# A change to a kernel

A Trainium2 kernel in raw Bass. Each change is traced through the code before it is run; then its result is given, and at the end why.

## The inputs

From the reference program:

~~~python
D_MODEL = 1024
BATCH = 1
SEQ = 1024
DEPTH = 1
PLE_DIM = 256
D_POOL = D_MODEL // 2
POOL_WINDOWS = (2, 4, 8, 16)
N_POOL_GROUPS = len(POOL_WINDOWS)
POOL_GROUP_DIM = D_POOL // N_POOL_GROUPS
SB_HEADS = 8
SB_HEAD_DIM = 64
D_SB = SB_HEADS * SB_HEAD_DIM
Q_BLOCK = 128
D_FF = ((8 * D_MODEL // 3 + 255) // 256) * 256
D_IN = D_POOL + 3 * D_SB + 2 * D_MODEL
RMS_EPS = 1e-6
ML_H = 4
ML_HD = D_MODEL // 8
ML_W = ML_H * ML_HD
ML_CONV = 4
ML_CHUNK = 64
ATT_H = 8
ATT_KV = 2
ATT_HD = 64
ATT_W = ATT_H * ATT_HD
WINDOW = 128
ATT_BLOCK = WINDOW
ROPE_THETA = 10000.0
MIX_W = ML_W + ATT_W
IN_COLS = 4 * ML_W + 2 * ML_H + ATT_W + 2 * ATT_KV * ATT_HD
D_FF_2 = 2816
FFN_CONV = 3
N_MOD = 6
_drawn_inputs = setup_inputs
def setup_inputs(seed=0):
    out = dict(first_inputs(seed))
    for name, value in second_inputs(seed + 1).items():
        if name != "x":
            out[name + "_2"] = value
    return out
def setup_inputs(seed=0):
    import zlib
    import numpy as np
    out = dict(_drawn_inputs(seed))
    spreads = {}
    factors = {'norm_mix': 4.479,
     'pool_scale': 6.354,
     'norm_ffn': 4.471,
     'norm_ple': 200.0,
     'norm_final': 2.759,
     'pre_mix_g_2': 3.991,
     'ml_conv_b_2': 64.0,
     'ml_i_b_2': 200.0,
     'ml_norm_g_2': 24.983,
     'attn_sinks_2': 51.912,
     'attn_norm_g_2': 15.416,
     'post_mix_g_2': 10.343,
     'pre_ffn_g_2': 2.919,
     'ffn_conv_b_2': 7.697,
     'post_ffn_g_2': 11.192}
    for name, (base, spread) in spreads.items():
        noise = np.random.default_rng([zlib.crc32(name.encode()), seed]).standard_normal(out[name].shape)
        drawn = base * np.exp(spread * noise) if base else spread * noise
        out[name] = __import__('jax').numpy.asarray(drawn.astype(out[name].dtype))
    for name, factor in factors.items():
        out[name] = (out[name] * factor).astype(out[name].dtype)
    return out
~~~

## The kernel

This version passes the check below. Parts that the changes do not touch are left out, as marked.

~~~python
from contextlib import ExitStack
import numpy as np
import concourse.bass as bass
from concourse import mybir
F32 = mybir.dt.float32
F32R = mybir.dt.float32r
BF16 = mybir.dt.bfloat16
ACT = mybir.ActivationFunctionType
ALU = mybir.AluOpType
AX = mybir.AxisListType
P = 128
T = 1024
D = 1024
KD = D // P
NB = T // P
HALF = 512
NH = T // HALF
EPS = 1e-6
# ... lines 19 to 26 left out
AT_H, AT_KV, AT_DIM = 8, 2, 64
# ... lines 28 to 33 left out
    at = 0
# ... lines 35 to 49 left out
def constants():
# ... lines 51 to 55 left out
    put("ones", np.ones((P, P), np.float32))
    k2 = np.arange(2 * P)[None, :]
    masks = np.where(j >= p, NEG, 0.0).astype(np.float32)
    half = AT_DIM // 2
# ... lines 60 to 70 left out
    inv = (np.float32(10000.0) ** (-np.arange(half, dtype=np.float32) / np.float32(half))).astype(np.float32)
    ang = (np.arange(T, dtype=np.float32)[None, :] * inv[:, None]).astype(np.float32).astype(np.float64)
# ... lines 73 to 75 left out
SHARED = {name: place for place, names in {
    "sigmoids": ("fail", "beta"),
    "weights": ("weight_hi", "y_part"),
    "weight_lows": ("weight_lo", "y"),
    "yb_low": ("yb_lo",),
    "rope_in": ("v_at", "v_at_raw"),
    "y_scaled": ("y_first", "y_scaled2", "end_norm"),
    "gate_sig": ("c_silu", "emb", "pg_sig", "silu", "g_sig", "gelu"),
    "vg_out": ("vg_raw",),
    "prob": ("prob_t_a", "sink_exp", "o_scale"),
    "mixed_hi": ("ya_hi", "pl_hi"),
    "ffn_hi": ("p_hi", "hid_hi", "ffn_in"),
    "ml_act": ("ml_inv", "num_sq", "inter_out", "k_tok", "d"),
# ... lines 89 to 91 left out
    "modulation": ("ada", "mod", "gain"),
    "gating_v": ("gate", "gate_scaled", "up", "pg", "pg_emb", "g_a", "g_b"),
    "ml_small": ("ml_ss_scaled", "ml_scale", "ml_den"),
    "at_small": ("o_den", "row_max", "at_max", "sink", "neg_max", "prob_t", "o_tok", "o_normed", "o_out"),
    "u_steps": ("u_sum", "u_mean", "u_zero", "u", "u_centred", "pooled"),
# ... lines 97 to 103 stand in the diff
    def __init__(self, nc, stack, known):
        self.nc, self.stack, self.known = nc, stack, known
        self.sems, self.value = {}, {}
        self.at = {}
# ... lines 108 to 113 left out
    def of(self, name, key, by=1):
        place, sem = self.sem(name)
        self.value[place] += by
        assert (name, key) not in self.at, (name, key)
        self.at[name, key] = self.value[place]
        return sem, by
class Await:
    def __init__(self, signals, engine):
        self.signals, self.engine, self.past = signals, engine, {}
    def wait_ge(self, name, key):
        place, sem = self.signals.sem(name)
        known = self.signals.known
        value = known[name, key] if known else 1
        if self.past.get(place, 0) < value:
            self.past[place] = value
            self.engine.wait_ge(sem, value)
    def own(self, name):
        place, sem = self.signals.sem(name)
        value = self.signals.value[place]
        if self.past.get(place, 0) < value:
            self.past[place] = value
            self.engine.wait_ge(sem, value)
class Pairs:
    def __init__(self, mem):
        self.mem, self.n, self.place, self.emptied = mem, 0, {}, [()] * 4
    def take(self, use, emptied):
        i = self.n % 4
        self.n += 1
        self.place[use] = i
        before, self.emptied[i] = self.emptied[i], emptied
        return before
    def begin(self, n, emptied):
        self.n, self.emptied = n, list(emptied)
    def whole(self, use):
        i = self.place[use]
        return self.mem[:, 2 * i:2 * i + 2, :].rearrange("p a b -> p (a b)")
    def half(self, use, n):
        return self.mem[:, 2 * self.place[use] + n, :]
# ... lines 152 to 155 left out
        for part in range(3):
# ... lines 157 to 197 left out
        for g, par, before in ((1, 0, False), (1, 0, True), (1, 1, False), (1, 1, True), (0, 0, False), (0, 1, False)):
# ... lines 199 to 201 left out
CHUNKS = mixing_chunks()
# ... lines 203 to 206 left out
    return max(i for i, (j, par, g, before, _, first, _) in enumerate(CHUNKS) if fits(j, par, g, first // 4))
def quad_where(fits):
    return max(q for q, (j, par, g, _) in enumerate(QUADS) if fits(j, par, g))
# ... lines 210 to 212 left out
def two_blocks(nc, io, known=None):
    with ExitStack() as ctx:
        S = Signals(nc, ctx, known)
# ... lines 216 to 224 left out
        mod = sb("mod", [P, 6 * KD])
        gain = sb("gain", [P, 4 * KD])
        w_raw = sb("w_raw", [P, 2, 1024])
        w_hi = sb("w_hi", [P, 2, 1024], F32R)
        w_lo = sb("w_lo", [P, 2, 1024], F32R)
        tmp = sb("tmp_mem", [P, 2, T])
        norm_row = sb("norm_row", [P, T])
        h_hi = sb("h_hi", [P, KD, T], F32R)
        h_lo = sb("h_lo", [P, KD, T], F32R)
        eps_col = sb("eps_col", [P, 2])
        psum = ctx.enter_context(nc.psum_tensor("psum_mem", [P, 8, HALF], F32))
        pairs = Pairs(psum)
        first = ExitStack()
# ... lines 238 to 305 left out
        at = ExitStack()
# ... lines 307 to 334 left out
        BESIDE = (GATES,) + tuple(range(16))
        def steps_beside(at_step):
            return 3 if at_step < NB else 2
# ... lines 338 to 345 stand in the diff
        with ExitStack() as xs:
            next_row = sb_in(xs, "next_row", [P, T])
            x_mid = sb_in(xs, "x_mid", [P, KD, T])
            plain_back = sb_in(xs, "plain_row_back", [P, T])
        with ExitStack() as ff:
            ffn_in = [sb_in(ff, f"ffn_conv_in{i}", [P, FP + T]) for i in range(2)]
# ... lines 352 to 362 left out
        def const(name, n=P, rows=P):
            return consts[0:rows, CONST[name]:CONST[name] + n]
        def vec(name, i=0, n=1):
            return vecs[:, VEC[name] + i:VEC[name] + i + n]
        def half_of(n):
            return slice(n * HALF, (n + 1) * HALF)
        def head_rows(par):
            return slice(64 * par, 64 * par + 64)
        def block_of(b):
            return slice(b * P, (b + 1) * P)
# ... lines 373 to 376 left out
        unit_end = {}
# ... lines 378 to 383 left out
        def tensor(e):
            w = Await(S, e)
            taken = [0]
            def take(name):
                n = taken[0]
                assert units[n][0] == name, (n, units[n][0], name)
                taken[0] = n + 1
                return n
            def h_rhs(stage, ks=range(KD), low=lambda k: "h_lo"):
                return [(h_hi[:, k, :], h_lo[:, k, :], (("h_hi", (stage, k)), (low(k), (stage, k)))) for k in ks]
            def keep_clock(out, n):
                for _ in range(n):
                    e.matmul(out[:, 0:P], const("ones"), const("ident"), start=True, stop=True, skip_group_check=True)
            def project(use, n, rhs, emptied, blocks=range(KD), beside=0):
# ... lines 398 to 401 left out
                for at, b in enumerate(blocks):
                    high, low = w_hi[:, i, block_of(b)], w_lo[:, i, block_of(b)]
                    x_high, x_low, events = rhs[at]
                    for event in events:
                        w.wait_ge(*event)
                    for part, (wt, x) in enumerate(((high, x_high), (high, x_low), (low, x_high))):
                        w.wait_ge("w_lo" if part == 2 else "w_hi", n)
                        for half in range(NH):
                            made = e.matmul(pairs.half(use, half), wt, x[:, half_of(half)],
                                            start=at == 0 and part == 0, stop=at == len(rhs) - 1 and part == 2,
                                            skip_group_check=True)
# ... lines 413 to 416 left out
            def one(name, use, rhs, emptied, blocks=range(KD)):
                for _ in project(use, take(name), rhs, emptied, blocks):
                    pass
            def two(names, uses, rhs, emptied, beside=0):
                steps = [project(use, take(name), rhs, until, beside=beside if use is uses[0] else 0)
                         for name, use, until in zip(names, uses, emptied)]
                for _ in range(KD - TAIL):
                    for s in steps:
                        next(s)
                for s in steps:
                    for _ in s:
                        pass
            def sum_partitions(stage, row, emptied, event=None, beside=0):
                use = ("sum", stage)
                for before in pairs.take(use, emptied):
                    w.wait_ge(*before)
                keep_clock(pairs.half(use, 0), beside)
                if event:
                    w.wait_ge(*event)
                for half in range(NH):
                    e.matmul(pairs.half(use, half), const("ones"), row[:, half_of(half)], start=True, stop=True,
                             skip_group_check=True).then_inc(*S.of("sum", (stage, half)))
# ... lines 439 to 456 left out
            def qkv_steps(j):
                for part in range(3):
                    n = take("w_qkv")
                    i = n % 2
                    for half in range(NH):
# ... lines 462 to 467 left out
                        for k in range(KD):
                            high, low = w_hi[:, i, block_of(k)], w_lo[:, i, block_of(k)]
# ... lines 470 to 472 left out
                            made = e.matmul(out, low, h_hi[:, k, cols], start=False, stop=k == KD - 1,
                                            skip_group_check=True)
# ... lines 475 to 482 left out
            def score(i):
                j, par, g, before, n, first, blocks = CHUNKS[i]
# ... lines 485 to 703 left out
            def attend_mix(n, g, filler):
# ... lines 705 to 707 left out
                for hp in range(HG // 2):
# ... lines 709 to 725 left out
                    for hh in range(2):
                        h = g * HG + 2 * hp + hh
                        for kb in kbs:
                            vb = (k0 // P + kb) * P + g * AT_DIM
                            made = e.matmul(bank(4)[:, h * AT_DIM:(h + 1) * AT_DIM],
                                            prob_t[hp][:, hh * 2 * P + kb * P:hh * 2 * P + (kb + 1) * P],
                                            v_at[:, vb:vb + AT_DIM], start=kb == 0, stop=kb == kbs[-1],
                                            skip_group_check=True)
# ... lines 734 to 748 left out
            steps = [(n, g) for n in range(NB) for g in range(AT_KV)]
# ... lines 750 to 829 left out
            def chunk_out(c):
# ... lines 831 to 835 left out
                for h in range(ML_H):
                    made = turn(bank(5)[:, block_of(h)], h_norm[c % 2][:, h, :])
                made.then_inc(*S.of("h_turned", c))
            order = (4, 5, 6, 7, 0, 1, 2, 3)
            rhs_out = [(h_hi[:, k, :], h_lo[:, k, :],
                        (("h_hi", ("ml", 7)), ("h_lo_g", ("ml", 7))) if k < 4 else
                        (("h_hi", ("back", k - 4)), ("h_lo", ("back", k - 4)))) for k in order]
# ... lines 843 to 853 left out
            rows_out = [project(("out2", m), take("w_out2"), rhs_out, (("y_scaled", m),), order) for m in range(2)]
            for _ in range(4):
                next(rows_out[0])
            chunk_out(NB - 1)
            for _ in range(4):
                next(rows_out[1])
# ... lines 860 to 892 stand in the diff
                cols = half_of(half)
                if half == 1:
                    w.wait_ge("inv_m", ("ffn2", 0))
                    keep_clock(bank(SUM_BANK), CLOCK_END)
                w.wait_ge("row_g", ("ffn2", 6, half))
                e.matmul(bank(SUM_BANK), const("ones"), norm_row[:, cols], start=True, stop=False, skip_group_check=True)
                w.wait_ge("square", ("ffn2", 7, half))
                e.matmul(bank(SUM_BANK), const("ones"), tmp[:, 0, cols], start=False, stop=True,
                         skip_group_check=True).then_inc(*S.of("sum", ("ffn2", half)))
            for i in range(4):
                for event in pairs.take(("end", i), ()):
                    w.wait_ge(*event)
            rhs_end = hidden("b", N_GROUPS - 1, hid_hi_b, hid_lo_b)
            ends = [take("w_down2") for _ in range(2)]
            for half in range(NH):
                for m in range(KD):
                    n, at = ends[m // 4], half * KD + m
                    i = n % 2
                    if at >= END_BANKS:
                        w.wait_ge("y_add", (N_GROUPS - 1, (at - END_BANKS) % KD, (at - END_BANKS) // KD))
                    for k, (x_high, x_low, events) in enumerate(rhs_end):
                        b = (m % 4) * FFN_GROUP + k
                        for event in events:
                            w.wait_ge(*event)
                        high, low = w_hi[:, i, block_of(b)], w_lo[:, i, block_of(b)]
                        for part, (wt, x) in enumerate(((high, x_high), (high, x_low), (low, x_high))):
                            w.wait_ge("w_lo" if part == 2 else "w_hi", n)
                            made = e.matmul(end_bank(half, m), wt, x[:, half_of(half)], start=k == 0 and part == 0,
                                            stop=k == FFN_GROUP - 1 and part == 2, skip_group_check=True)
# ... lines 922 to 927 left out
        def added(stage, k):
            return ("row_v" if k >= KD - 2 or stage == "a" else "row_g"), (stage, k)
        def scalar(e):
# ... lines 931 to 941 left out
            def unit():
                taken[0] += 1
                ahead(1)
            def logarithms():
                e.preload_act_table_set("natural_log_exp_and_others")
            def square(stage, k, out, in_, scale=1.0):
                e.activation(out, in_, ACT.Square, bias=0.0, scale=scale).then_inc(*S.of("square", (stage, k)))
            def inverse(stage, row, t, sums=None, eps=0):
                logarithms()
                for half in range(NH):
                    cols = half_of(half)
                    r = row[:, cols]
                    w.wait_ge("sum", (stage, half) if sums is None else (stage, sums, half))
                    e.activation(r, pairs.half(("sum", stage), half), ACT.Ln, bias=eps_col[:, eps:eps + 1],
                                 scale=1.0 / D).then_inc(*S.of("inv", (stage, half, "ln")))
                    w.own("inv")
                    e.activation(r, r, ACT.Exp, bias=0.0, scale=-0.5).then_inc(*S.of("inv", (stage, half, "exp")))
                    w.own("inv")
                    e.activation(t[:, cols], r, ACT.Square, bias=0.0,
                                 scale=(0.5 / D) ** 0.5).then_inc(*S.of("inv", (stage, half, "square")))
# ... lines 962 to 1016 left out
            for i in range(len(CHUNKS) + MIX_AFTER + 5):
# ... lines 1018 to 1035 left out
                if 0 <= i - 2 < len(CHUNKS):
                    t = i - 2
                    n, blocks, q = CHUNKS[t][4], CHUNKS[t][6], t // 4
# ... lines 1039 to 1313 left out
            steps = [(n, g) for n in range(NB) for g in range(AT_KV)]
# ... lines 1315 to 1394 left out
            for c in range(NB):
# ... lines 1396 to 1409 left out
                if c == EARLY:
                    for _ in filler:
                        pass
                    ahead(2)
                    attention_back(0)
                if c in OPENED:
# ... lines 1416 to 1420 left out
                    logarithms()
# ... lines 1422 to 1431 left out
            chunk_out(NB - 1)
            w.wait_ge("state", (7, 3))
            w.wait_ge("h_lo_g", ("ml", 7))
# ... lines 1435 to 1478 stand in the diff
                    for i in range(g * FFN_GROUP, (g + 1) * FFN_GROUP):
# ... lines 1480 to 1486 stand in the diff
                            if n == 0:
                                s = tmp[:, i % 2, :]
                                w.wait_ge("ffn_conv", (i, 0))
# ... lines 1490 to 1493 left out
                        e.copy(hid_hi_b[g % 2][:, i % FFN_GROUP, :], tmp[:, i % 2, :]).then_inc(
                            *S.of("hid_hi", ("b", i)))
                if g > 0:
                    for half in range(2):
                        unit()
# ... lines 1499 to 1505 stand in the diff
                w.wait_ge("y_add", (N_GROUPS - 1, m, half))
                if half == 0 and m in (1, 2):
                    w.wait_ge("hid_lo", ("b", KF - 3 + m))
                elif m >= 3:
                    w.wait_ge("row_g", ("ffn2", m - 2, half))
                e.activation(norm_row[:, cols] if m == 0 else tmp[:, (m - 1) % 2, cols], y[:, m, cols], ACT.Square,
                             bias=0.0, scale=1.0).then_inc(*S.of("square", ("ffn2", m, half)))
            def end_inverse(half):
                r = norm_row[:, half_of(half)]
                w.wait_ge("sum", ("ffn2", half))
                e.activation(r, bank(SUM_BANK), ACT.Ln, bias=eps_col[:, 0:1],
                             scale=1.0 / D).then_inc(*S.of("inv", ("ffn2", half, "ln")))
                w.own("inv")
                e.activation(r, r, ACT.Exp, bias=0.0, scale=-0.5).then_inc(*S.of("inv", ("ffn2", half, "exp")))
                w.own("inv")
                e.activation(tmp[:, 1, half_of(half)], r, ACT.Square, bias=0.0,
                             scale=(0.5 / D) ** 0.5).then_inc(*S.of("inv", ("ffn2", half, "square")))
            def end_norm(half):
                w.wait_ge("inv_v", ("ffn2", half))
                w.wait_ge("y_add", (N_GROUPS - 1, KD - 1, half))
                e.copy(bank(NORM_BANKS[half]), norm_row[:, half_of(half)]).then_inc(*S.of("end_norm", half))
            def end_gain(half, m):
                w.own("square")
                e.activation(y[:, m, half_of(half)], y[:, m, half_of(half)], ACT.Copy, bias=0.0,
                             scale=gain[:, 3 * KD + m:3 * KD + m + 1]).then_inc(*S.of("y_scaled2", (m, half)))
            logarithms()
# ... lines 1532 to 1547 left out
        def vector(e):
            w = Await(S, e)
            def inverse(stage, row, t, eps=EPS):
                for half in range(NH):
                    cols, v = half_of(half), pairs.half(("sum", stage), half)
                    w.wait_ge("inv", (stage, half, "square"))
                    e.scalar_tensor_tensor(out=t[:, cols], in0=v, scalar=D * eps, in1=t[:, cols], op0=ALU.add,
                                           op1=ALU.mult).then_inc(*S.of("inv_m", (stage, half)))
                    w.own("inv_m")
                    e.scalar_tensor_tensor(out=row[:, cols], in0=t[:, cols], scalar=1.5, in1=row[:, cols],
                                           op0=ALU.subtract, op1=ALU.mult,
                                           reverse0=True).then_inc(*S.of("inv_v", (stage, half)))
            def add_square(stage, k, row, t):
                w.wait_ge("square", (stage, k))
                if stage != "a":
                    w.wait_ge(*added(stage, k - 1))
                elif k == 1:
                    w.wait_ge("square", (stage, 0))
                else:
                    w.own("row_v")
                e.tensor_tensor(row, row, t, ALU.add).then_inc(*S.of("row_v", (stage, k)))
# ... lines 1569 to 1823 left out
                e.tensor_tensor(mod[:, cols], pairs.whole(("mod", part))[:, 0:KD], vec("b_ada", part * KD, KD),
                                ALU.add).then_inc(*S.of("mod", part))
# ... lines 1826 to 1912 left out
            def normed_to_h(stage, x, row, gains, shifts):
                def low(k):
                    w.wait_ge("h_hi", (stage, k))
                    e.scalar_tensor_tensor(out=h_lo[:, k, :], in0=tmp[:, k % 2, :], scalar=shifts(k),
                                           in1=h_hi[:, k, :].bitcast(F32), op0=ALU.add,
                                           op1=ALU.subtract).then_inc(*S.of("h_lo", (stage, k)))
                w.own("inv_v")
                for k in range(KD):
                    if k >= 2:
                        w.own("h_lo")
                    e.scalar_tensor_tensor(out=tmp[:, k % 2, :], in0=x[:, k, :], scalar=gains(k), in1=row[:, :],
                                           op0=ALU.mult, op1=ALU.mult).then_inc(*S.of("normed", (stage, k)))
                    if k > 0:
                        low(k - 1)
                low(KD - 1)
# ... lines 1928 to 2095 left out
            steps = [(n, g) for n in range(NB) for g in range(AT_KV)]
# ... lines 2097 to 2202 left out
            def attention_back(j):
                w.wait_ge("h_hi", ("back", j))
                e.tensor_tensor(h_lo[:, 4 + j, :], tmp[:, j % 2, :], h_hi[:, 4 + j, :].bitcast(F32),
                                ALU.subtract).then_inc(*S.of("h_lo", ("back", j)))
# ... lines 2207 to 2231 left out
            w.wait_ge("h_hi", ("ml", 7))
            w.wait_ge("h_lo_g", ("ml", 7))
            for m in range(KD):
# ... lines 2235 to 2263 stand in the diff
                e.memset(ffn_in[n][:, 0:FP], 0.0).then_inc(*S.of("ffn_zero", n))
            w.own("ffn_zero")
            for g in range(N_GROUPS + 1):
                if g < N_GROUPS:
                    for i in range(g * FFN_GROUP, (g + 1) * FFN_GROUP):
                        s = tmp[:, i % 2, :]
                        for n, (c, dst) in enumerate(((i, s), (KF + i, ffn_value[:, :]))):
                            w.wait_ge("ffn_in", (i, n))
                            if n == 0:
                                if i >= 2:
# ... lines 2274 to 2280 stand in the diff
                                 vec("ffn_conv_b", c), "ffn_conv", (i, n))
                        w.wait_ge("gelu", i)
                        w.own("ffn_conv")
# ... lines 2284 to 2287 left out
                        e.tensor_tensor(hid_lo_b[g % 2][:, i % FFN_GROUP, :], s,
                                        hid_hi_b[g % 2][:, i % FFN_GROUP, :].bitcast(F32),
                                        ALU.subtract).then_inc(*S.of("hid_lo", ("b", i)))
                if 1 < g < N_GROUPS:
                    for m in range(KD):
                        w.wait_ge("full", ("w_down2", g - 1, m))
                        w.wait_ge("y_first", (0, m))
                        w.own("y_add")
                        e.tensor_tensor(y[:, m, :], y[:, m, :], pairs.whole(("w_down2", g - 1, m)),
                                        ALU.add).then_inc(*S.of("y_add", (g - 1, m)))
            def end_add(half, m):
                cols = half_of(half)
                w.wait_ge("full", ("w_down2", N_GROUPS - 1, m, half))
                w.own("y_add")
                e.tensor_tensor(y[:, m, cols], y[:, m, cols], end_bank(half, m),
                                ALU.add).then_inc(*S.of("y_add", (N_GROUPS - 1, m, half)))
            def end_inverse(half):
                t, r = tmp[:, 1, half_of(half)], norm_row[:, half_of(half)]
                w.wait_ge("inv", ("ffn2", half, "square"))
                e.scalar_tensor_tensor(out=t, in0=bank(SUM_BANK), scalar=D * EPS, in1=t, op0=ALU.add,
                                       op1=ALU.mult).then_inc(*S.of("inv_m", ("ffn2", half)))
                w.own("inv_m")
                e.scalar_tensor_tensor(out=r, in0=t, scalar=1.5, in1=r, op0=ALU.subtract, op1=ALU.mult,
                                       reverse0=True).then_inc(*S.of("inv_v", ("ffn2", half)))
# ... lines 2312 to 2336 left out
        def gpsimd(e):
# ... lines 2338 to 2349 left out
            def unit():
                taken[0] += 1
                ahead(1)
            def add_square(stage, k, row, t):
                w.wait_ge("square", (stage, k))
                w.wait_ge(*(("square", (stage, 0)) if k == 1 else added(stage, k - 1)))
                e.tensor_tensor(row, row, t, ALU.add).then_inc(*S.of("row_g", (stage, k)))
# ... lines 2357 to 2499 left out
            def chunk_out(c):
                w.wait_ge("h_hi", ("ml", c))
                e.tensor_tensor(h_lo[:, 0:ML_H, block_of(c)], h_norm[c % 2][:, :, :],
                                h_hi[:, 0:ML_H, block_of(c)].bitcast(F32),
                                ALU.subtract).then_inc(*S.of("h_lo_g", ("ml", c)))
            def early_out(h):
                w.wait_ge("h_hi", ("early", h))
                e.tensor_tensor(h_lo[:, h, 0:EARLY * P], q_ml[h][:, 0:EARLY * P],
                                h_hi[:, h, 0:EARLY * P].bitcast(F32),
                                ALU.subtract).then_inc(*S.of("h_lo_g", ("early", h)))
            chunk_scores(0)
            for c in range(NB):
# ... lines 2512 to 2520 left out
                    chunk_out(c - 1)
                if c == EARLY + 1:
                    for h in range(ML_H):
# ... lines 2524 to 2547 stand in the diff
                if g < N_GROUPS:
                    for i in range(g * FFN_GROUP, (g + 1) * FFN_GROUP):
                        if i > 0:
# ... lines 2551 to 2555 left out
            for half in range(NH):
                cols = half_of(half)
                for m in range(1, KD - 1):
                    w.wait_ge("square", ("ffn2", m, half))
                    if m > 1:
                        w.own("row_g")
                    else:
                        w.wait_ge("square", ("ffn2", 0, half))
                    e.tensor_tensor(norm_row[:, cols], norm_row[:, cols], tmp[:, (m - 1) % 2, cols],
                                    ALU.add).then_inc(*S.of("row_g", ("ffn2", m, half)))
            for half in range(NH):
                cols = half_of(half)
                w.wait_ge("inv_v", ("ffn2", half))
                for k in END_POOL[half]:
                    w.wait_ge("y_scaled2", (k, half))
                    e.tensor_tensor(y[:, k, cols], y[:, k, cols], norm_row[:, cols],
                                    ALU.mult).then_inc(*S.of("y_normed_g", ("x_out_g", k, half)))
                    w.wait_ge(f"in_x{k}", "last")
                    w.own("y_normed_g")
                    e.tensor_tensor(x_last[:, k, cols], x_last[:, k, cols], y[:, k, cols],
                                    ALU.add).then_inc(*S.of("x_out_g", (k, half)))
        def sync(e):
# ... lines 2578 to 2587 left out
            def unit(n=1):
                taken[0] += n
                ahead(1)
# ... lines 2591 to 2737 left out
            def attention_back(j):
                if j >= 2:
                    w.wait_ge("h_hi", ("back", j - 2))
                    w.wait_ge("h_lo", ("back", j - 2))
# ... lines 2742 to 2759 left out
            w.wait_ge("h_lo", ("back", 3))
            e.dma_start(plain_back[:, :], io["row_park"]).then_inc(*S.of("in_row", 0, 16))
            for m in range(KD):
                unit()
                for k in range(2 * m, min(2 * m + 2, KD)):
                    e.dma_start(x_mid[:, k, :], io["x_park"][k]).then_inc(*S.of(f"in_x{k}", "mid", 16))
# ... lines 2766 to 2772 stand in the diff
                    for i in range(g * FFN_GROUP, (g + 1) * FFN_GROUP):
                        if i > 0:
                            unit()
# ... lines 2776 to 2779 left out
            for k in range(KD):
                w.wait_ge(f"parked{k}", "mid")
            w.wait_ge("full", ("w_down2", N_GROUPS - 2, KD - 1))
            w.wait_ge("hid_lo", ("b", KF - 1 - FFN_GROUP))
            for k in range(KD):
                e.dma_start(x_last[:, k, :], io["x_park"][k]).then_inc(*S.of(f"in_x{k}", "last", 16))
            for half in range(NH):
                for k in range(KD):
                    w.wait_ge("x_out_g" if k in END_POOL[half] else "x_out", (k, half))
                    e.dma_start(io["out"][k][:, half_of(half)],
                                x_last[:, k, half_of(half)]).then_inc(*S.of("out", (k, half), 16))
# ... lines 2791 to 2798 left out
def stripes(w, first=0, last=None, k=KD, m=1):
    w = w[:, first:last]
# ... lines 2801 to 2833 left out
    for name, key in (("norm_mix", "norm_mix"), ("norm_ffn", "norm_ffn"), ("norm_ple", "norm_ple"),
                      ("norm_final", "norm_final"), ("pool_scale", "pool_scale"), ("pre_mix_g", "pre_mix_g_2"),
                      ("ml_conv_w", "ml_conv_w_2"), ("ml_conv_b", "ml_conv_b_2"), ("ml_norm_g", "ml_norm_g_2"),
                      ("attn_norm_g", "attn_norm_g_2"), ("post_mix_g", "post_mix_g_2"),
                      ("pre_ffn_g", "pre_ffn_g_2"), ("ffn_conv_w", "ffn_conv_w_2"), ("ffn_conv_b", "ffn_conv_b_2"),
                      ("post_ffn_g", "post_ffn_g_2"), ("b_ada", "b_ada_2"), ("c", "c_2")):
# ... lines 2840 to 2865 left out
~~~

## The check

Each version is built for the chip and then run in the instruction-level simulator with its race detector on. The run must end, and the outputs must be finite and agree with the reference within bounds. A version can fail by a data race, a semaphore race, a deadlock, NaN or inf, wrong values, a read of memory that it has not written, or a refusal by the build. The simulator fills memory that was never written with NaN and refuses most reads of bytes that still belong to an earlier tile.

## Change 1, to the kernel above

~~~diff
--- before.py
+++ after.py
@@ -97,7 +97,7 @@
     "branches": ("by_a", "by_b", "merged"),
     "rotated": ("rot_sin", "q_at", "k_both"),
     "tap": ("conv_zero", "ffn_zero", "conv", "ffn_conv", "ffn_prod", "early_gated", "h_early"),
-    "normed_sum": ("y_normed", "x_final", "y_add"),
+    "normed_sum": ("norm_copy", "y_normed", "x_final", "y_add"),
     "normed_sum_g": ("y_normed_g", "x_mid_g", "x_out_g"),
 }.items() for name in names}
 class Signals:
@@ -338,8 +338,11 @@
         STEPS_FIRST, STEPS_BETWEEN, STEPS_CHUNK = 4, 8, 4
         OPENED = (2, 2, 4, 5)
         GATED_FROM = OPENED
-        CLOCK_VALUES, CLOCK_NORM, CLOCK_CHUNK, CLOCK_SQUARE, CLOCK_END = 5, 38, (11, 18, 24), 15, 11
+        CLOCK_VALUES, CLOCK_NORM, CLOCK_CHUNK, CLOCK_END = 5, 38, (11, 18, 24), 11
         EARLY = 5
+        MID_POOL = (2, 5, 7)
+        def summed(k):
+            return "x_mid_g" if k in MID_POOL else "x_mid"
         FP = FFN_CONV - 1
         ys = ExitStack()
         y = sb_in(ys, "y_mem", [P, KD, T])
@@ -860,33 +863,92 @@
             for row in rows_out:
                 for _ in row:
                     pass
-            for m in range(2, KD):
+            for m in range(2, 6):
                 one("w_out2", ("out2", m), rhs_out, (("y_scaled", m),), order)
                 if m == 2:
                     w.wait_ge("in_row", 0)
                     sum_partitions("plain", plain_back, (("inv_m", ("plain", 1)),))
-            use = ("sum", "mid")
-            for event in pairs.take(use, (("inv_m", ("mid", 1)),)):
+            def halved(use, n, half, rhs, blocks=range(KD)):
+                i, cols = n % 2, half_of(half)
+                for at, b in enumerate(blocks):
+                    high, low = w_hi[:, i, block_of(b)], w_lo[:, i, block_of(b)]
+                    x_high, x_low, events = rhs(at, half)
+                    for event in events:
+                        w.wait_ge(*event)
+                    for part, (wt, x) in enumerate(((high, x_high), (high, x_low), (low, x_high))):
+                        w.wait_ge("w_lo" if part == 2 else "w_hi", n)
+                        made = e.matmul(pairs.half(use, half), wt, x[:, cols], start=at == 0 and part == 0,
+                                        stop=at == KD - 1 and part == 2, skip_group_check=True)
+                    if at == KD - 1:
+                        made.then_inc(*S.of("full", use + (half,)))
+                    yield
+                unit_end[n] = ("full", use + (half,))
+            def add_up(use, half, row, first, last):
+                made = e.matmul(pairs.half(use, half), const("ones"), row[:, half_of(half)], start=first, stop=last,
+                                skip_group_check=True)
+                if last:
+                    made.then_inc(*S.of("sum", (use[1], half)))
+            ends = [take("w_out2") for _ in range(2)]
+            sum_out, sum_mid = ("sum", "out2"), ("sum", "mid")
+            for m in (6, 7):
+                for event in pairs.take(("out2", m), (("y_scaled", (7, 1)), ("x_mid", (6, 1)))):
+                    w.wait_ge(*event)
+            for event in pairs.take(sum_mid, (("normed", ("ffn2", 7, 1)),)):
                 w.wait_ge(*event)
-            sum_partitions("out2", norm_row, (("inv_m", ("out2", 1)),), ("row_v", ("out2", 7)))
-            keep_clock(pairs.half(use, 0), CLOCK_NORM)
-            w.wait_ge("y_scaled", 7)
-            for k in range(KD):
-                if k == 1:
-                    keep_clock(pairs.half(("out2", 7), 0), CLOCK_SQUARE)
-                w.wait_ge("square", ("mid", k))
-                for half in range(NH):
-                    e.matmul(pairs.half(use, half), const("ones"), tmp[:, (k + 1) % 2, half_of(half)], start=k == 0,
-                             stop=k == KD - 1, skip_group_check=True).then_inc(*S.of("sum", ("mid", k, half)))
+            for event in pairs.take(sum_out, (("x_mid", (6, 1)),)):
+                w.wait_ge(*event)
+            def rhs_half(at, half):
+                return rhs_out[at]
+            for m in (6, 7):
+                for _ in halved(("out2", m), ends[m - 6], 0, rhs_half, order):
+                    pass
+            row = halved(("out2", 6), ends[0], 1, rhs_half, order)
+            for at in range(KD):
+                next(row)
+                if at == 2:
+                    w.wait_ge("row_g", ("out2", 5))
+                    add_up(sum_out, 0, norm_row, True, False)
+                    w.wait_ge("square", ("out2", 6, 0))
+                    add_up(sum_out, 0, tmp[:, 0, :], False, False)
+                elif at == 3:
+                    w.wait_ge("square", ("out2", 7, 0))
+                    add_up(sum_out, 0, tmp[:, 1, :], False, True)
+            for _ in row:
+                pass
+            for _ in halved(("out2", 7), ends[1], 1, rhs_half, order):
+                pass
+            add_up(sum_out, 1, norm_row, True, False)
+            w.wait_ge("square", ("out2", 6, 1))
+            add_up(sum_out, 1, tmp[:, 0, :], False, False)
+            w.wait_ge("square", ("out2", 7, 1))
+            add_up(sum_out, 1, tmp[:, 1, :], False, True)
+            for half in range(NH):
+                for k in range(KD):
+                    w.wait_ge("square", ("mid", k, half))
+                    add_up(sum_mid, half, y[:, k, :], k == 0, k == KD - 1)
+            h_ffn2 = [(h_hi[:, k, :], h_lo[:, k, :],
+                       (("h_hi", ("ffn2", k, 1)), ("h_lo", ("ffn2", k, 1)))) for k in range(KD)]
             for g in range(N_GROUPS + 1):
                 if g < N_GROUPS:
                     for i in range(g * FFN_GROUP, (g + 1) * FFN_GROUP):
                         if i == 0:
-                            two(("w_gate2", "w_up2"), (("gate2", 0), ("up2", 0)), h_rhs("ffn2"),
-                                ((("ffn_in", (0, 0)),), (("ffn_in", (0, 1)),)), CLOCK_NORM)
+                            firsts = [(("gate2", 0), take("w_gate2")), (("up2", 0), take("w_up2"))]
+                            for n, (use, _) in enumerate(firsts):
+                                for event in pairs.take(use, (("ffn_in", (0, n)),)):
+                                    w.wait_ge(*event)
+                            for half in range(NH):
+                                steps = [halved(use, n, half, lambda k, half: (
+                                    h_hi[:, k, :], h_lo[:, k, :],
+                                    (("h_hi", ("ffn2", k, half)), ("h_lo", ("ffn2", k, half))))) for use, n in firsts]
+                                for _ in range(KD):
+                                    for s in steps:
+                                        next(s)
+                                for s in steps:
+                                    for _ in s:
+                                        pass
                         else:
-                            one("w_gate2", ("gate2", i), h_rhs("ffn2"), (("ffn_in", (i, 0)),))
-                            one("w_up2", ("up2", i), h_rhs("ffn2"), (("ffn_in", (i, 1)),))
+                            one("w_gate2", ("gate2", i), h_ffn2, (("ffn_in", (i, 0)),))
+                            one("w_up2", ("up2", i), h_ffn2, (("ffn_in", (i, 1)),))
                 if 0 < g < N_GROUPS:
                     down(g - 1, "w_down2", hidden("b", g - 1, hid_hi_b, hid_lo_b), "y_first" if g == 1 else "y_add")
             def end_sum(half):
@@ -1435,44 +1497,79 @@
             w.wait_ge("h_lo", ("back", 3))
             w.wait_ge("intra", (7, 1))
             w.wait_ge("h_turned", 7)
-            for m in range(KD):
-                unit()
-                out = pairs.whole(("out2", m))
-                w.wait_ge("full", ("out2", m))
+            def out_row(m, half=None):
+                whole = half is None
+                cols = slice(0, T) if whole else half_of(half)
+                out = pairs.whole(("out2", m)) if whole else pairs.half(("out2", m), half)
+                key = m if whole else (m, half)
+                w.wait_ge("full", ("out2", m) if whole else ("out2", m, half))
                 if m >= 3:
-                    w.wait_ge(*added("out2", m - 2))
+                    w.wait_ge(*added("out2", min(m - 2, 5)))
                 if m == 4:
                     w.wait_ge("inv_v", ("plain", 1))
-                square("out2", m, norm_row[:, :] if m == 0 else tmp[:, m % 2, :], out)
-                e.activation(y[:, m, :], out, ACT.Copy, bias=0.0,
-                             scale=gain[:, KD + m:KD + m + 1]).then_inc(*S.of("y_scaled", m))
+                e.activation(norm_row[:, cols] if m == 0 else tmp[:, m % 2, cols], out, ACT.Square, bias=0.0,
+                             scale=1.0).then_inc(*S.of("square", ("out2", m) if whole else ("out2", m, half)))
+                e.activation(y[:, m, cols], out, ACT.Copy, bias=0.0,
+                             scale=gain[:, KD + m:KD + m + 1]).then_inc(*S.of("y_scaled", key))
+            for m in range(6):
+                unit()
+                out_row(m)
                 if m == 2:
                     w.wait_ge(*added("out2", 2))
                     inverse("plain", plain_back, tmp[:, 0, :])
-            w.wait_ge("row_v", ("out2", 6))
-            inverse("out2", norm_row, tmp[:, 0, :])
-            for k in range(KD):
-                w.wait_ge("x_mid_g" if k % 3 == 2 else "x_mid", k)
-                if k == 0:
-                    w.wait_ge("row_v", ("out2", 7))
-                elif k == 1:
-                    w.wait_ge("inv_v", ("out2", 1))
-                else:
-                    w.wait_ge("sum", ("mid", k - 2, 1))
-                square("mid", k, tmp[:, (k + 1) % 2, :], x_mid[:, k, :])
+            def inverse_half(stage, half, row, t):
+                cols = half_of(half)
+                r = row[:, cols]
+                w.wait_ge("sum", (stage, half))
+                e.activation(r, pairs.half(("sum", stage), half), ACT.Ln, bias=eps_col[:, 0:1],
+                             scale=1.0 / D).then_inc(*S.of("inv", (stage, half, "ln")))
+                w.own("inv")
+                e.activation(r, r, ACT.Exp, bias=0.0, scale=-0.5).then_inc(*S.of("inv", (stage, half, "exp")))
+                w.own("inv")
+                e.activation(t[:, cols], r, ACT.Square, bias=0.0,
+                             scale=(0.5 / D) ** 0.5).then_inc(*S.of("inv", (stage, half, "square")))
+            def mid_square(k, half):
+                w.wait_ge(summed(k), (k, half))
+                e.activation(y[:, k, half_of(half)], x_mid[:, k, half_of(half)], ACT.Square, bias=0.0,
+                             scale=1.0).then_inc(*S.of("square", ("mid", k, half)))
+            def h_row(k, half):
+                cols = half_of(half)
+                w.wait_ge("normed", ("ffn2", k, half))
+                w.wait_ge("full", ("out2", KD - 1, 1))
+                e.activation(h_hi[:, k, cols], tmp[:, k % 2, cols], ACT.Identity,
+                             bias=mod[:, 3 * KD + k:3 * KD + k + 1], scale=1.0).then_inc(*S.of("h_hi", ("ffn2", k, half)))
+            unit()
+            logarithms()
+            out_row(6, 0)
+            out_row(7, 0)
+            inverse_half("out2", 0, norm_row, tmp[:, 0, :])
+            out_row(6, 1)
+            unit()
+            mid_square(0, 0)
+            mid_square(1, 0)
+            out_row(7, 1)
+            mid_square(2, 0)
+            inverse_half("out2", 1, norm_row, tmp[:, 0, :])
+            mid_square(3, 0)
+            mid_square(4, 0)
             ahead(2)
-            w.wait_ge("sum", ("mid", 6, 1))
-            inverse("mid", next_row, tmp[:, 1, :], sums=7)
-            for k in range(KD):
-                w.wait_ge("normed", ("ffn2", k))
-                w.wait_ge("full", ("out2", KD - 1))
-                e.activation(h_hi[:, k, :], tmp[:, k % 2, :], ACT.Identity, bias=mod[:, 3 * KD + k:3 * KD + k + 1],
-                             scale=1.0).then_inc(*S.of("h_hi", ("ffn2", k)))
+            for k in (6, 5, 7):
+                mid_square(k, 0)
+            mid_square(0, 1)
+            mid_square(1, 1)
+            inverse_half("mid", 0, next_row, tmp[:, 1, :])
+            for k in (3, 2, 4, 6, 5, 7):
+                mid_square(k, 1)
+            for half in range(NH):
+                for k in range(KD):
+                    h_row(k, half)
+                    if half == 0 and k == 3:
+                        inverse_half("mid", 1, next_row, tmp[:, 1, :])
             taken[0] += 2
             ahead(1)
             for k in range(KD):
                 w.wait_ge(f"parked{k}", "mid")
-            w.wait_ge("h_lo", ("ffn2", KD - 1))
+            w.wait_ge("h_lo", ("ffn2", KD - 1, 1))
             w.wait_ge("ffn_zero", 1)
             for g in range(N_GROUPS + 1):
                 if g < N_GROUPS:
@@ -1480,7 +1577,7 @@
                         for n, name in enumerate(("gate2", "up2")):
                             if i > 0:
                                 unit()
-                            w.wait_ge("full", (name, i))
+                            w.wait_ge("full", (name, i) if i > 0 else (name, 0, 1))
                             if i > 0:
                                 w.wait_ge("ffn_conv", (i - 1, n))
                             e.copy(ffn_in[n][:, FP:], pairs.whole((name, i))).then_inc(*S.of("ffn_in", (i, n)))
@@ -1499,7 +1596,7 @@
                         for m in range(4 * half, 4 * half + 4):
                             if g == 1:
                                 w.wait_ge("full", ("w_down2", 0, m))
-                                w.wait_ge("x_mid_g" if m % 3 == 2 else "x_mid", m)
+                                w.wait_ge("sum", ("mid", 1))
                                 e.copy(y[:, m, :], pairs.whole(("w_down2", 0, m))).then_inc(*S.of("y_first", (0, m)))
             def end_square(half, m):
                 cols = half_of(half)
@@ -2235,29 +2332,58 @@
                 if m == 0:
                     inverse("plain", plain_back, tmp[:, 0, :])
                     w.own("inv_v")
-                if m >= 6:
-                    add_square("out2", m, norm_row[:, :], tmp[:, m % 2, :])
                 w.wait_ge(f"in_x{m}", "mid")
                 e.scalar_tensor_tensor(out=x_mid[:, m, :], in0=x_mid[:, m, :], scalar=vec("norm_final", m),
                                        in1=plain_back[:, :], op0=ALU.mult, op1=ALU.mult).then_inc(*S.of("x_final", m))
-            def normed_sum(x, y_name, x_name):
+            def inverse_half(stage, half, row, t):
+                cols, v = half_of(half), pairs.half(("sum", stage), half)
+                w.wait_ge("inv", (stage, half, "square"))
+                e.scalar_tensor_tensor(out=t[:, cols], in0=v, scalar=D * EPS, in1=t[:, cols], op0=ALU.add,
+                                       op1=ALU.mult).then_inc(*S.of("inv_m", (stage, half)))
+                w.own("inv_m")
+                e.scalar_tensor_tensor(out=v, in0=t[:, cols], scalar=1.5, in1=row[:, cols], op0=ALU.subtract,
+                                       op1=ALU.mult, reverse0=True).then_inc(*S.of("inv_v", (stage, half)))
+                if stage == "out2":
+                    e.scalar_tensor_tensor(out=row[:, cols], in0=t[:, cols], scalar=1.5, in1=row[:, cols],
+                                           op0=ALU.subtract, op1=ALU.mult,
+                                           reverse0=True).then_inc(*S.of("norm_copy", half))
                 w.own("inv_v")
+            def normed_sum(half):
+                cols, norm = half_of(half), pairs.half(("sum", "out2"), half)
+                w.wait_ge("y_scaled", (7, half))
                 w.own("x_final")
+                for i, k in enumerate(k for k in range(KD) if k not in MID_POOL):
+                    t = pairs.half(("out2", 6 + i % 2), half)
+                    e.tensor_tensor(t, y[:, k, cols], norm, ALU.mult).then_inc(*S.of("y_normed", (k, half)))
+                    w.own("y_normed")
+                    e.tensor_tensor(x_mid[:, k, cols], x_mid[:, k, cols], t, ALU.add).then_inc(*S.of("x_mid", (k, half)))
+            def normed_to_ffn(half):
+                cols, norm = half_of(half), pairs.half(("sum", "mid"), half)
+                def low(k):
+                    w.wait_ge("h_hi", ("ffn2", k, half))
+                    e.scalar_tensor_tensor(out=h_lo[:, k, cols], in0=tmp[:, k % 2, cols],
+                                           scalar=mod[:, 3 * KD + k:3 * KD + k + 1],
+                                           in1=h_hi[:, k, cols].bitcast(F32), op0=ALU.add,
+                                           op1=ALU.subtract).then_inc(*S.of("h_lo", ("ffn2", k, half)))
+                w.own("x_mid")
+                w.wait_ge("x_mid_g", (MID_POOL[-1], half))
                 for k in range(KD):
-                    if k % 3 != 2:
-                        w.wait_ge(y_name, k)
-                        e.tensor_tensor(y[:, k, :], y[:, k, :], norm_row[:, :],
-                                        ALU.mult).then_inc(*S.of("y_normed", (x_name, k)))
-                        w.own("y_normed")
-                        e.tensor_tensor(x[:, k, :], x[:, k, :], y[:, k, :], ALU.add).then_inc(*S.of(x_name, k))
-            inverse("out2", norm_row, tmp[:, 0, :])
-            normed_sum(x_mid, "y_scaled", "x_mid")
-            inverse("mid", next_row, tmp[:, 1, :])
-            w.wait_ge("x_mid_g", 5)
-            w.own("x_mid")
-            w.wait_ge("sum", ("mid", 7, 1))
-            normed_to_h("ffn2", x_mid, next_row, lambda k: gain[:, 2 * KD + k:2 * KD + k + 1],
-                        lambda k: mod[:, 3 * KD + k:3 * KD + k + 1])
+                    if k >= 2:
+                        w.own("h_lo")
+                    e.scalar_tensor_tensor(out=tmp[:, k % 2, cols], in0=x_mid[:, k, cols],
+                                           scalar=gain[:, 2 * KD + k:2 * KD + k + 1], in1=norm, op0=ALU.mult,
+                                           op1=ALU.mult).then_inc(*S.of("normed", ("ffn2", k, half)))
+                    if k > 0:
+                        low(k - 1)
+                low(KD - 1)
+            inverse_half("out2", 0, norm_row, tmp[:, 0, :])
+            normed_sum(0)
+            inverse_half("out2", 1, norm_row, tmp[:, 0, :])
+            normed_sum(1)
+            inverse_half("mid", 0, next_row, tmp[:, 1, :])
+            normed_to_ffn(0)
+            inverse_half("mid", 1, next_row, tmp[:, 1, :])
+            normed_to_ffn(1)
             for k in range(KD):
                 w.wait_ge(f"parked{k}", "mid")
             for n in range(2):
@@ -2274,7 +2400,7 @@
                                     w.wait_ge("hid_hi", ("b", i - 2))
                                     w.wait_ge("hid_lo", ("b", i - 2))
                                 else:
-                                    w.wait_ge("h_hi", ("ffn2", KD - 1))
+                                    w.wait_ge("h_hi", ("ffn2", KD - 1, 1))
                             else:
                                 w.own("ffn_prod")
                             taps(ffn_in[n], dst, FFN_CONV, lambda q: vec("ffn_conv_w", 2 * KF * q + c),
@@ -2524,24 +2650,26 @@
                         early_out(h)
             chunk_out(NB - 1)
             w.wait_ge("state", (7, 3))
-            for m in range(KD):
+            for m in range(6):
                 unit()
-                if 0 < m < 6:
+                if 0 < m:
                     add_square("out2", m, norm_row[:, :], tmp[:, m % 2, :])
-            def normed_sum(stage, x, y_name, x_name):
-                w.wait_ge("inv_v", (stage, 1))
-                for k in range(2, KD, 3):
-                    w.wait_ge(y_name, k)
-                    e.tensor_tensor(y[:, k, :], y[:, k, :], norm_row[:, :],
-                                    ALU.mult).then_inc(*S.of("y_normed_g", (x_name, k)))
-                    if x_name == "x_mid_g":
-                        w.wait_ge("x_final", k)
-                    else:
-                        w.wait_ge(f"in_x{k}", "last")
+            def normed_sum(half):
+                cols = half_of(half)
+                w.wait_ge("norm_copy", half)
+                w.wait_ge("y_scaled", (7, half))
+                for k in MID_POOL:
+                    e.tensor_tensor(y[:, k, cols], y[:, k, cols], norm_row[:, cols],
+                                    ALU.mult).then_inc(*S.of("y_normed_g", (k, half)))
+                    w.wait_ge("x_final", k)
                     w.own("y_normed_g")
-                    e.tensor_tensor(x[:, k, :], x[:, k, :], y[:, k, :], ALU.add).then_inc(*S.of(x_name, k))
-            normed_sum("out2", x_mid, "y_scaled", "x_mid_g")
+                    e.tensor_tensor(x_mid[:, k, cols], x_mid[:, k, cols], y[:, k, cols],
+                                    ALU.add).then_inc(*S.of("x_mid_g", (k, half)))
+            unit()
+            normed_sum(0)
+            unit()
             ahead(2)
+            normed_sum(1)
             taken[0] += 2
             ahead(1)
             for g in range(N_GROUPS + 1):
@@ -2766,7 +2894,7 @@
             ahead(2)
             unit(2)
             for k in range(KD):
-                w.wait_ge("x_mid_g" if k % 3 == 2 else "x_mid", k)
+                w.wait_ge(summed(k), (k, 1))
                 e.dma_start(io["x_park"][k], x_mid[:, k, :]).then_inc(*S.of(f"parked{k}", "mid", 16))
             for g in range(N_GROUPS + 1):
                 if g < N_GROUPS:
~~~

### Trace

1. The hunks, in order.
- `SHARED`: `norm_copy` joins the semaphore `normed_sum` (VectorE).
- Constants: `CLOCK_SQUARE` goes; `MID_POOL = (2, 5, 7)` and `summed(k)` arrive.
- Tensor: rows 6 and 7 of `out2` and the first `gate2`/`up2` run by halves (`halved`); `add_up` fills `sum_out` and `sum_mid`; four `pairs.take` with new release events, ahead of the matmuls; `full`, `sum`, `unit_end`.
- Scalar: `out_row`, `inverse_half`, `mid_square` (now writes `y`), `h_row`; `tmp`, `norm_row`, `next_row`, `h_hi`.
- Scalar: key `("full", (name, 0, 1))`; `y_first` waits on `("sum", ("mid", 1))`.
- Vector: `add_square` for m = 6, 7 goes; `inverse_half` writes the PSUM sum bank; `normed_sum` uses banks of `("out2", 6/7)` as scratch; `normed_to_ffn`; key `("h_hi", ("ffn2", 7, 1))`.
- GpSimd: `normed_sum(half)` on `y`, `x_mid`, `norm_row`.
- Sync: parking waits on `summed(k), (k, 1)`.

2. Pair rotation. Name the pair of `("out2", 2)` A. Takes after it: plain B, out2 3 C, 4 D, 5 A, 6 B, 7 C, `sum_mid` D, `sum_out` A, gate2 0 B, up2 0 C, gate2 1 D, up2 1 A. Row 6 waits `inv_m ("plain", 1)`, row 7 `y_scaled 3`, `sum_mid` `y_scaled 4`, `sum_out` `y_scaled 5`; each is the last reader of that pair. For B and C the release is `y_scaled (7, 1)` and `x_mid (6, 1)`. VectorE's k list is 0, 1, 3, 4, 6, so k = 6 is its last scratch read, in both pairs by value on one in-order engine. D is released by `normed ("ffn2", 7, 1)`, the last read of `norm`. A is released by `x_mid (6, 1)`, after the last `y_normed` read. The four releases cover their readers.

3. Accumulation. Each half is its own bank. `add_up(sum_out, 0, ...)` opens with `start=True` on bank A0 while row 6 half 1 accumulates in B1, so no bits of another open group are cleared. The sum is `norm_row` (squares 0 to 5, after `row_g ("out2", 5)`) plus `tmp[:, 0]` (square 6) plus `tmp[:, 1]` (square 7): eight squares. VectorE later overwrites banks A, B, C and D; the next matmul groups there begin with `start=at == 0 and part == 0`, which overwrites.

4. Legality of the PSUM operands. The Trainium skill, "PSUM — Partial Sum Buffer", allows VectorE fp32 writes and at most one PSUM tensor input. `inv_m` reads `v` only; `inv_v` has two SBUF inputs and PSUM output; `tensor_tensor(t, y, norm)` reads one PSUM input; `x_mid += t` one; `normed` one. GpSimd reads `norm_row` in SBUF, written by `norm_copy`. All legal.

5. `tmp[:, 0]` around the `out2` inverse. `out_row(6, 0)` waits `added("out2", 4)`, the last reader of `tmp[:, 0]`; `out_row(7, 0)` waits `added("out2", 5)`. The Square in `inverse_half("out2", 0)` overwrites `tmp[:, 0, half 0]` after `sum ("out2", 0)`; the increment rides on the third matmul, and the PSUM page states matmuls complete in program order, so the read of square 6 is done. `Ln` overwrites `norm_row[:, half 0]` under the same wait. Half 1 repeats this with `sum ("out2", 1)`.

6. `y` as the home of the mid squares. `mid_square(k, half)` waits `summed(k), (k, half)`. On VectorE that add follows `w.own("y_normed")`, on GpSimd `w.own("y_normed_g")`, so the reads of `y` are finished. `y_first` waits `sum ("mid", 1)`, the last matmul that reads `y`. Scalar writes the squares in the order 6, 5, 7 while TensorE waits by value for k = 0..7; a wait for k = 5 also covers 6. Closed.

7. `tmp[:, 1]` around `inverse_half("mid", half, next_row, tmp[:, 1, :])`. Half 0: ScalarE's Square comes after `sum ("mid", 0)`, long after TensorE read square `(7, 0)`. Half 1: it touches columns 512..1023 while `normed_to_ffn(0)` uses 0..511, and follows `sum ("mid", 1)`. VectorE then runs `inv_m`, `inv_v`, `w.own("inv_v")`, and only then writes `normed` k = 1 into `tmp[:, 1, cols]`.

8. Does `normed` k = 0 overwrite `tmp[:, 0, cols]` while `norm_copy` still reads it? `norm_copy` shares the semaphore with `y_normed` and is issued first, so the first `w.own("y_normed")` of `normed_sum(half)` includes it. The `inv_v` read is covered by `w.own("inv_v")`. For k ≥ 2, `w.own("h_lo")` covers `low(k - 2)`, which waited on `h_hi (k - 2)`, ScalarE's read of the same slot. `norm_copy` itself reads `t` after `w.own("inv_m")` and `row` after `inv (…, "square")`, which is also ScalarE's last read of `row`.

9. Scratch reuse in `normed_sum`. i = 0, 2, 4 use pair B, i = 1, 3 pair C. The write at i = 2 follows `w.own("y_normed")` of i = 1, whose value includes `x_mid` of i = 0, the reader of that bank, since both names sit in `normed_sum`. `w.wait_ge("y_scaled", (7, half))` puts ScalarE's reads of B and C halves before the first write. In half 0, TensorE writes B1 and C1, other banks.

10. Bank sharing on the sum banks. ScalarE's `Ln` reads A0 or D0 before `inv (…, "square")`, VectorE touches it after. TensorE writes A1 while VectorE works on A0. No two engines meet on a bank.

11. `h_hi` and `h_lo` overwrites. `h_row` waits `full ("out2", 7, 1)`, the last matmul on the old `h`; `low(k)` follows `h_hi`. `h_ffn2` waits on half 1 keys, which by value cover half 0.

12. Cycles. ScalarE `mid_square(0, 0)` needs VectorE `normed_sum(0)`, which needs `inv ("out2", 0)` and `y_scaled (7, 0)`, both earlier on ScalarE. `mid_square(2, 0)` needs GpSimd, which needs `norm_copy 0`, `y_scaled (7, 0)` and `x_final 2` and has `unit()` calls and `add_square` for rows 1 to 5 ahead. `mid_square(0, 1)` needs `inv ("out2", 1)`, already issued. `inverse_half("mid", 1)` at k = 3 needs squares `(k, 1)`, all issued; `h_row(0..3, 0)` need `normed_to_ffn(0)`, which needs `inv ("mid", 0)`. TensorE reaches gate2 0 after `x_mid (6, 1)`. No cycle among these.

13. Weight slots. Both `ends` units are held until their half 1 ends. ScalarE makes 6 + 1 + 1 `unit()` calls, as does GpSimd, eight as before. The seventh call prepares unit 7, whose slot unit 5 freed; the eighth comes after `out_row(6, 1)`, when `full ("out2", 6, 1)` is met. `unit_end[n]` is set twice and the last value, half 1, stays, provided the generator is drained: `for _ in row: pass` and `for _ in s: pass` do that. The body of `ahead` and the order in which engines are traced are left out. Sync's `unit()` for row 7 precedes only `x_mid` loads for k beyond 7, none exist after m = 3, so a blocked weight load delays no `in_x`.

14. Keys. `sum ("plain", half)` comes from `sum_partitions`; `full (name, 0, 1)` is `use + (half,)`; `y_normed (k, half)` is a two-element key, and the later VectorE uses at lines 2312 to 2336 are left out, while GpSimd's use `("x_out_g", k, half)`. `x_final` is read by GpSimd after `w.wait_ge("x_final", k)`. Parking waits `(k, 1)`, which covers half 0 on the same engine.

15. Weighing. The trace found no printed line that leaves two engines' accesses unordered, a cycle, or an illegal operand. The riskiest new access is VectorE's write into banks of `("out2", 6/7)`, closed by `w.wait_ge("y_scaled", (7, half))`, by `w.own("y_normed")`, and by the release `("x_mid", (6, 1))`. The remaining doubt lies in the omitted `ahead`. The version is expected to pass.

Verdict before the run: it passes the check (chance of passing: 77 in 100).

### Result

The version passed the check. It also gave the right result on a Trainium2 chip.

## Why change 1 passed

A near version failed with a data race:

~~~text
PsumBankConflict: PSUM bank conflict (core 0): DVE READ(psum_mem) and the earlier Activation READ(psum_mem) both use PSUM bank 2, partitions 0-31, and nothing orders them: the earlier instruction is Activation instruction #1108 and engine DVE is only synchronized with Activation instructions through #1105.
Prior Instruction I-16260 : ACT TensorCopy wait:S[s_inv_v]>=11 out=[dt.float32@norm_row_set:[[1024, 128], [1, 512]]] in=[dt.float32@psum_mem_set+1024:[[4096, 128], [1, 512]]]  update:S[s_y_scaled]++1
[cut]
~~~

From that version to this one:

~~~diff
--- before.py
+++ after.py
@@ -80,5 +80,5 @@
     "yb_low": ("yb_lo",),
     "rope_in": ("v_at", "v_at_raw"),
-    "y_scaled": ("y_first", "norm_copy", "y_scaled2", "end_norm"),
+    "y_scaled": ("y_first", "y_scaled2", "end_norm"),
     "gate_sig": ("c_silu", "emb", "pg_sig", "silu", "g_sig", "gelu"),
     "vg_out": ("vg_raw",),
@@ -98,5 +98,5 @@
     "rotated": ("rot_sin", "q_at", "k_both"),
     "tap": ("conv_zero", "ffn_zero", "conv", "ffn_conv", "ffn_prod", "early_gated", "h_early"),
-    "normed_sum": ("y_normed", "x_final", "y_add"),
+    "normed_sum": ("norm_copy", "y_normed", "x_final", "y_add"),
     "normed_sum_g": ("y_normed_g", "x_mid_g", "x_out_g"),
 }.items() for name in names}
@@ -1529,7 +1529,4 @@
                 e.activation(t[:, cols], r, ACT.Square, bias=0.0,
                              scale=(0.5 / D) ** 0.5).then_inc(*S.of("inv", (stage, half, "square")))
-            def norm_to_sbuf(half):
-                w.wait_ge("inv_v", ("out2", half))
-                e.copy(norm_row[:, half_of(half)], pairs.half(("sum", "out2"), half)).then_inc(*S.of("norm_copy", half))
             def mid_square(k, half):
                 w.wait_ge(summed(k), (k, half))
@@ -1548,5 +1545,4 @@
             inverse_half("out2", 0, norm_row, tmp[:, 0, :])
             out_row(6, 1)
-            norm_to_sbuf(0)
             unit()
             mid_square(0, 0)
@@ -1557,5 +1553,4 @@
             mid_square(3, 0)
             mid_square(4, 0)
-            norm_to_sbuf(1)
             ahead(2)
             for k in (6, 5, 7):
@@ -2349,4 +2344,8 @@
                 e.scalar_tensor_tensor(out=v, in0=t[:, cols], scalar=1.5, in1=row[:, cols], op0=ALU.subtract,
                                        op1=ALU.mult, reverse0=True).then_inc(*S.of("inv_v", (stage, half)))
+                if stage == "out2":
+                    e.scalar_tensor_tensor(out=row[:, cols], in0=t[:, cols], scalar=1.5, in1=row[:, cols],
+                                           op0=ALU.subtract, op1=ALU.mult,
+                                           reverse0=True).then_inc(*S.of("norm_copy", half))
                 w.own("inv_v")
             def normed_sum(half):
~~~

The easiest place to break is the bank `pairs.half(("sum", "out2"), half)`. VectorE writes the inverse norm there (`out=v`) and reads it as `norm` through all of `normed_sum`. GpSimd cannot read PSUM, so it needs the same values in `norm_row`.

The near version made that copy on ScalarE: `e.copy(norm_row[:, half_of(half)], pairs.half(("sum", "out2"), half))`, behind `inv_v` only. VectorE's multiply by `norm`, its only read of that bank after `inv_v`, is free after the same `inv_v` and never waits on `norm_copy`. The message shows this: I-16260 copies `psum_mem` into `norm_row`, both engines read bank 2, and VectorE is ordered only through Activation instruction #1105, while the copy is #1108.

The rule comes from the message and from the Trainium skill, "PSUM — Partial Sum Buffer": two engines on one bank and quadrant collide, a read against a read included, and colliding readers mostly get wrong data. The near version on a chip: not run.

The block `if stage == "out2":` keeps it right. VectorE recomputes the value from the SBUF operands `t` and `row` into `norm_row` and touches no PSUM. While the bank holds this sum, ScalarE's only access to it is `Ln`, finished before `("inv", (stage, half, "square"))`, which VectorE awaits. With `norm_copy` on `normed_sum`, the first `w.own("y_normed")` also covers its read of `tmp[:, 0]`, and GpSimd waits on `norm_copy`.

The trace in hindsight. The forecast was right. Step 10 decided it: ScalarE leaves the sum bank before VectorE enters; steps 4 and 8 closed the operands and the reads of `norm_copy`. Step 15 ranked the scratch banks riskiest; the near version failed on the sum bank instead.

Step 13 is false in "Sync's `unit()` for row 7 precedes only `x_mid` loads for k beyond 7": the `ahead(2)`, `unit(2)` and all eight parking DMAs follow it too. Its conclusion about the `"mid"` loads holds.

Step 9 is false in "both names sit in `normed_sum`": that entry lists `norm_copy`, `y_normed`, `x_final` and `y_add`, not `x_mid`. The scratch reuse is still ordered, because VectorE runs its queue in order: the `x_mid` add of i = 0 is issued before the `y_normed` multiply of i = 1, whose completion `w.own("y_normed")` awaits.

Step 13 guessed at the left-out `ahead` when it said which unit each call prepares, and step 14 rested on left-out `y_normed` keys. The pass shows that neither hid a fault: no hang, no race, no duplicate key. It does not show which unit each call prepares.

To carry over. When a change keeps a value in a PSUM bank and also needs it in SBUF, list every engine that touches that bank and find the wait between each pair, reads against reads included. Producing the SBUF copy on the engine that already holds the bank removes the pair.
